# A change to a kernel

A Trainium2 kernel in raw Bass. Each change is traced through the code before it is run; then its result is given, and at the end why.

## The inputs

From the reference program:

~~~python
D_MODEL = 1024
BATCH = 1
SEQ = 256
DEPTH = 1
CHUNK = 64
RWKV_HEAD_DIM = 64
RWKV_WIDTH = D_MODEL
RWKV_HEADS = RWKV_WIDTH // RWKV_HEAD_DIM
CONV_WIDTH = D_MODEL
CONV_KERNEL = 31
DECAY_LORA = D_MODEL // 16
A_LORA = D_MODEL // 16
V_LORA = D_MODEL // 32
G_LORA = D_MODEL // 8
D_FF = -(-8 * D_MODEL // (3 * 256)) * 256
N_IN_COLS = 3 * RWKV_WIDTH + 2 * CONV_WIDTH + 2 * D_MODEL
RMS_EPS = 1e-6
LN_EPS = 1e-5
GN_EPS = 64e-5
DEPTH_2 = 2
N_MIXERS = 2
N_SSD = (DEPTH_2 + 1) // 2
N_FOX = DEPTH_2 // 2
EPS = 1e-6
SSD_EXPAND = 2
SSD_D_INNER = SSD_EXPAND * D_MODEL
SSD_HEAD_DIM = 64
SSD_HEADS = SSD_D_INNER // SSD_HEAD_DIM
SSD_GROUPS = 4
SSD_HPG = SSD_HEADS // SSD_GROUPS
SSD_STATE = 128
SSD_CONV = 4
SSD_CHUNK = 128
SSD_CONV_DIM = SSD_D_INNER + 2 * SSD_GROUPS * SSD_STATE
SSD_IN_DIM = SSD_D_INNER + SSD_CONV_DIM + SSD_HEADS
FOX_HEAD_DIM = 64
FOX_HEADS = D_MODEL // FOX_HEAD_DIM
FOX_D = FOX_HEADS * FOX_HEAD_DIM
FOX_IN_DIM = 4 * FOX_D + FOX_HEADS
def setup_inputs(seed=0):
    out = dict(first_inputs(seed))
    for name, value in second_inputs(seed + 1).items():
        if name != "x":
            out[name + "_2"] = value
    return out
def setup_inputs(seed=0):
    import zlib
    import numpy as np
    out = dict(_drawn_inputs(seed))
    spreads = {}
    factors = {'decay_w1': 4.08,
     'decay_w2': 4.126,
     'k_k': 2.744,
     'gn_b': 8.0,
     'conv_b': 4.208,
     'conv_ln_b': 8.0,
     'mix_norm_g_2': 6.533,
     'ffn_norm_g_2': 8.0,
     'ssd_conv_b_2': 7.052,
     'ssd_d_2': 145.309,
     'ssd_norm_g_2': 8.0,
     'fox_b_f_2': 12.407,
     'fox_q_norm_g_2': 88.845,
     'fox_k_norm_g_2': 34.262,
     'ffn_conv_b_2': 8.0,
     'final_norm_g_2': 22.673}
    for name, (base, spread) in spreads.items():
        noise = np.random.default_rng([zlib.crc32(name.encode()), seed]).standard_normal(out[name].shape)
        drawn = base * np.exp(spread * noise) if base else spread * noise
        out[name] = __import__('jax').numpy.asarray(drawn.astype(out[name].dtype))
    for name, factor in factors.items():
        out[name] = (out[name] * factor).astype(out[name].dtype)
    return out
~~~

## The kernel

This version passes the check below. Parts that the changes do not touch are left out, as marked.

~~~python
from contextlib import ExitStack
import concourse.bass as bass
from concourse import mybir
F32 = mybir.dt.float32
F32R = mybir.dt.float32r
ALU = mybir.AluOpType
ACT = mybir.ActivationFunctionType
AX_X = mybir.AxisListType.X
P = 128
T = 256
D = 1024
KC = D // P
# ... lines 13 to 16 left out
LOOKAHEAD = 3
# ... lines 18 to 23 left out
SSD_INNER, SSD_HEADS, SSD_GROUPS, SSD_TAPS = 2048, 32, 4, 4
SSD_Z, SSD_XBC = SSD_INNER // P, (SSD_INNER + 2 * SSD_GROUPS * P) // P
# ... lines 26 to 48 left out
def build(nc, a, out, stop=99, dump=None):
    ctx = ExitStack()
    with ctx:
        sems = {}
        def sem(name):
            if name not in sems:
                sems[name] = ctx.enter_context(nc.semaphore(name))
            return sems[name]
# ... lines 57 to 65 left out
        sub = sb("sub", [P, 12, T])
        arena_base = nc.sbuf_base
        pj = sb("pj", [P, 96, T])
        ident = sb("ident", [P, P])
        ones = sb("ones", [P, P])
# ... lines 71 to 76 left out
        eps = sb("eps", [P, 3])
# ... lines 78 to 84 left out
        d_skip = sb("d_skip", [P, SSD_Z])
        par_rows = params_of(a)
        col, n_rows = {}, 0
        for name, n, _ in par_rows:
# ... lines 89 to 107 left out
        tmp2 = sub[:, 0:8, :]
        lora_w, lora_a, lora_g = sub[0:64, 8, :], sub[0:64, 9, :], sub[:, 10, :]
# ... lines 110 to 114 left out
        flat_sub = sub[:, :, :].rearrange("p a b -> p (a b)")
# ... lines 116 to 124 left out
        g_tile = [sub[:, i, :] for i in (0, 1)]
        s_tile = [sub[:, i, :] for i in (2, 3)]
        u_tile = [sub[:, i, :] for i in (4, 5)]
        a_tile = [sub[:, i, :] for i in (6, 7)]
        c_tile = [sub[:, i, :] for i in (8, 9)]
        z_t, xbc, y_ssd = pj[:, 0:16, :], pj[:, 16:40, :], pj[:, 40:56, :]
# ... lines 131 to 139 left out
        conv_in = [sub[:, i, :] for i in range(4)]
        conv_sig = [sub[:, 4 + i, :] for i in range(4)]
        dt_z, dt_e, dt, acs = (sub[0:SSD_HEADS, i, :] for i in (8, 9, 10, 11))
        tok_heads = sb("tok_heads", [P, 5, SSD_HEADS])
        da_end, da_exp = small[:, 0:P], small[:, P:T]
        eab = sub[:, 0:8, :].rearrange("p a b -> p (a b)").rearrange("p (m l) -> p m l", l=P)
        b_tok = x_gain[:, 0:2, :].rearrange("p a b -> p (a b)").rearrange("p (g n) -> p g n", g=SSD_GROUPS)
        yz_hi = nc.alloc_sbuf_tensor_at("yz_hi", [P, SSD_Z, T], F32R, offset=arena_base + 56 * T * 4)
        yz_lo = nc.alloc_sbuf_tensor_at("yz_lo", [P, SSD_Z, T], F32R, offset=arena_base + 16 * T * 4)
# ... lines 149 to 161 left out
        pb = [ctx.enter_context(nc.psum_tensor(f"pb{i}", [P, 512], F32)) for i in range(8)]
# ... lines 163 to 181 left out
        L = {}
# ... lines 183 to 206 left out
        layer("ssd_out", k_split(a["ssd_w_out_2"][0], [8, 8], 2), [8, 8] * 2, k_split=2)
# ... lines 208 to 257 left out
        def pe_layer(pe, ly, hi, lo, in_ready, in_base, hook=None, after_first=None):
            def body(u, p, last):
# ... lines 260 to 263 left out
                for m in range(M_PER_UNIT):
# ... lines 265 to 267 left out
                    for k in range(nk):
# ... lines 269 to 273 left out
                        mm = pe.matmul(o, w_lo[m][:, k, :], hi[:, k0 + k, :], start=False, stop=final and k == nk - 1)
                    mm.then_inc(sem("block_done"), 1)
# ... lines 276 to 288 left out
        def dve_rest(dve, ly, u, p, m):
            s = (ly.u0 + p) % 2
            nk = ly.nkc[u] if isinstance(u, int) else KC
            dve.wait_ge(sem("w_hi_ready"), ly.item0 + M_PER_UNIT * u + m + 1)
            dve.tensor_tensor(w_lo[m][:, 0:nk, :], raw[s][:, 0:nk, m * P:(m + 1) * P], w_hi[m][:, 0:nk, :].bitcast(F32),
                              ALU.subtract).then_inc(sem("w_lo_ready"), 1)
        def ahead(split, eng, ly):
            for m in range(LOOKAHEAD):
                split(eng, ly, 0, 0, m)
        def split_next(split, eng, ly, nxt, u, p, m, last):
            if m + LOOKAHEAD < M_PER_UNIT:
                split(eng, ly, u, p, m + LOOKAHEAD)
            elif not last:
                split(eng, ly, u + 1, (p + 1) % 2, m + LOOKAHEAD - M_PER_UNIT)
            elif nxt:
                split(eng, nxt, 0, 0, m + LOOKAHEAD - M_PER_UNIT)
# ... lines 305 to 311 left out
        def dve_layer(dve, ly, out_block, hook=None, rest_last=False, nxt=None):
            def body(u, p, last):
                for m in range(M_PER_UNIT):
                    if not rest_last:
                        split_next(dve_rest, dve, ly, nxt, u, p, m, last)
# ... lines 317 to 319 left out
                    if rest_last:
                        split_next(dve_rest, dve, ly, nxt, u, p, m, last)
# ... lines 322 to 332 left out
            def go(self, ins):
                ins.then_inc(self.sem, 1)
                self.n += 1
            def sync(self):
                self.eng.wait_ge(self.sem, self.n)
            def link(self, ins):
                self.go(ins)
                self.sync()
# ... lines 341 to 359 left out
        STAGE = {"rk": 1, "v": 2, "lora_in": 2, "lora_out": 2, "ug": 3, "z": 3, "conv_out": 6, "rwkv_out": 6, "w_out": 6,
                 "up0": 7, "down0": 7, "ssd_z": 8, "ssd_xbc": 8, "ssd_dt": 8, "ssd_out": 8, "up1": 9, "down1": 9,
                 "fox_qk": 10, "fox_f": 10, "fox_vg": 10, "fox_out": 10, "up2": 11, "down2": 11}
        @block.sync
        def _(sp):
            sp.dma_start(x_tok, a["x"][0].rearrange("(c p) d -> p c d", p=P)).then_inc(sem("x_loaded"), 16)
            load_params(sp, range(1), "par_first", slice(0, None, 2))
            for ly in order:
# ... lines 368 to 390 left out
                if ly is order[0]:
                    for u in range(len(ly)):
                        if u == 2:
# ... lines 394 to 397 left out
                            for h in range(2):
                                for i, name in enumerate(("fox_q_norm_g_2", "fox_k_norm_g_2")):
                                    sp.dma_start(fox_g[64 * h:64 * h + 64, i:i + 1], a[name][0].rearrange("(d a) -> d a", a=1)).then_inc(sem("small_loaded"), 16)
                                sp.dma_start(d_skip[64 * h:64 * h + 64, :],
                                              a["ssd_d_2"][0].rearrange("(m t a) -> t a m", t=2, a=1)[h].broadcast_to([64, SSD_Z]), allow_slow_non_contiguous=True).then_inc(sem("small_loaded"), 16)
# ... lines 403 to 405 left out
            if stop < 12:
                sp.wait_ge(sem("small_loaded"), 16 * 9)
                sp.wait_ge(sem("dump_ready"), 1)
                sp.dma_start(dump[0], eval(dump[1], dict(x_res=x_res, pj=pj, sub=sub, slot=slot, lab_t=lab_t, rstd=rstd, mt=mt, bk=bk, R=R, K=K))).then_inc(sem("out_done"), 16)
# ... lines 410 to 416 left out
        def _(pool):
            ch = Chain(pool, "pool_chain")
            go, sync, link = ch.go, ch.sync, ch.link
            go(pool.memset(ident[:, :], 0.0))
# ... lines 421 to 424 left out
            go(pool.memset(ones[:, :], 1.0))
            for i, e in enumerate((RMS_EPS, LN_EPS, GN_EPS)):
                go(pool.memset(eps[:, i:i + 1], e))
            sync()
            link(pool.affine_select(out=ident[:, :], in_=ident[:, :], compare_op=ALU.not_equal, fill=1.0, base=0,
# ... lines 430 to 432 left out
            link(pool.tensor_tensor(later[:, :], ones[:, :], tri[:, :], ALU.subtract))
# ... lines 434 to 440 left out
            for b in range(4):
                rows = slice(32 * b, 32 * b + 32)
                link(pool.tensor_copy(g_mask[rows, 0:CHUNK], tri[rows, rows]))
                link(pool.tensor_tensor(g_mask[rows, CHUNK:2 * CHUNK], tri[rows, rows], ident[rows, rows], ALU.subtract))
# ... lines 445 to 461 left out
            for i, dst in enumerate((KK, A, G)):
                link(pool.tensor_tensor(slot(dst), xx, par_tiles_of("mu_wag", i), ALU.mult))
                pool.tensor_tensor(slot(dst), slot(dst), h, ALU.add).then_inc(sem("lora_x"), 1)
# ... lines 465 to 471 left out
            link(pool.tensor_tensor(v, v, tmp2, ALU.add))
# ... lines 473 to 482 left out
            def conv_tap(s):
# ... lines 484 to 487 left out
                if s:
                    pool.tensor_tensor(o, o, tap_prod[s % 2][:, 0:POOL_TILES, 0:T - s], ALU.add).then_inc(sem("tap_summed"), 1)
# ... lines 490 to 522 left out
            def xbc_silu(u, p, last):
                for m in range(M_PER_UNIT):
                    j = 4 * u + m
                    t = xbc[:, j, :] if isinstance(u, int) else pj[:, bass.ds(SSD_Z + j, 1), :].rearrange("p a b -> p (a b)")
# ... lines 527 to 554 left out
        def _(act):
# ... lines 556 to 558 left out
            def norm_in(n, between=None):
                name, o = NORMS[n]
                for k in range(KC):
                    act.wait_ge(sem("x_ready"), KC * n + k + 1)
                    act.activation(x_hi[:, k, :], x_res[:, k, :], ACT.Copy, scale=par_col(name, o + k)).then_inc(sem("x_hi_ready"), 1)
                if between:
                    between()
                for k in range(KC):
                    act.activation(sub[:, k, :], x_res[:, k, :], ACT.Square).then_inc(sem("sq_ready"), 1)
            def inverse_root(bank):
                link(act.activation(rs[:, :], pb[bank][:, 0:T], ACT.Ln, bias=eps[:, 0:1], scale=1.0 / D))
                act.activation(rstd[:, :], rs[:, :], ACT.Exp, scale=-0.5).then_inc(sem("rstd_ready"), 1)
# ... lines 571 to 574 left out
            norm_in(0, lambda: ahead(act_head, act, L["rk"]))
# ... lines 576 to 585 left out
            for f, (dst, bias) in enumerate(((W, "decay_w0"), (A, "a_0"), (G, None))):
                for j in range(4):
# ... lines 588 to 590 left out
                    if bias:
                        go(act.activation(slot(dst)[:, 2 * j, :], bank[:, 0:T], ACT.Sigmoid, bias=par_col(bias, 2 * j)))
                        act.activation(slot(dst)[:, 2 * j + 1, :], bank[:, T:2 * T], ACT.Sigmoid,
                                       bias=par_col(bias, 2 * j + 1)).then_inc(sem("lora_ready"), 1)
# ... lines 595 to 598 left out
            def prep(u, m):
                i = M_PER_UNIT * u + m
                if i == 0:
                    act.wait_ge(sem("kk_max"), 4)
                    link(act.activation(slot(TMP), slot(TMP), ACT.Ln))
                    act.activation(slot(TMP), slot(TMP), ACT.Exp, scale=-0.5).then_inc(sem("kk_root"), 1)
# ... lines 605 to 607 left out
            def decays(u, m):
                if (u, m) == (0, 0):
                    act.wait_ge(sem("cum_ready"), KC)
                    act.activation(slot(W), slot(TMP), ACT.Exp, scale=-EXP_MINUS_HALF).then_inc(sem("decay_ready"), 1)
                    act.wait_ge(sem("decay_ready"), 1)
                    act.activation(slot(TMP), slot(TMP), ACT.Exp, scale=EXP_MINUS_HALF).then_inc(sem("decay_ready"), 1)
            ahead(act_head, act, L["v"])
# ... lines 615 to 638 left out
            def tap_products(first, last):
                for s in range(first, min(last, CONV_TAPS)):
                    if s >= 3:
                        act.wait_ge(sem("tap_summed"), s - 2)
                    for k in range(POOL_TILES):
                        w = par_col("conv_dw", KC * (CONV_TAPS - 1 - s) + k)
                        if s == 0:
                            ins = act.activation(slot(GATE)[:, k, :], slot(U)[:, k, :], ACT.Identity, scale=w, bias=par_col("conv_b", k))
                        else:
                            ins = act.activation(tap_prod[s % 2][:, k, 0:T - s], slot(U)[:, k, 0:T - s], ACT.Copy, scale=w)
# ... lines 649 to 664 left out
            for c in range(NCHUNK):
# ... lines 666 to 679 left out
                if c == NCHUNK - 2:
# ... lines 681 to 683 left out
                    ahead(act_head, act, L["conv_out"])
            act.wait_ge(sem("ln_var"), 1)
            link(act.activation(rs[:, :], pb[6][:, 0:T], ACT.Ln, bias=eps[:, 1:2], scale=1.0 / D))
            act.activation(rs[:, :], rs[:, :], ACT.Exp, scale=-0.5).then_inc(sem("ln_root"), 1)
            for k in range(KC):
                act.wait_ge(sem("ln_ready"), k + 1)
                w, s = par_col("conv_ln_w", k), par_col("conv_ln_b", k)
                go(act.activation(slot(U)[:, k, :], slot(GATE)[:, k, :], ACT.Sigmoid, scale=w, bias=s))
                act.activation(slot(TMP)[:, k, :], slot(GATE)[:, k, :], ACT.Identity, scale=w, bias=s).then_inc(sem("ln_sig"), 1)
# ... lines 693 to 699 left out
            for b in range(4):
                act.activation(slot(TMP)[:, 2 * b:2 * b + 2, :], pb[b][:, :], ACT.Ln, bias=eps[:, 2:3], scale=1.0 / HEAD).then_inc(sem("gn_root"), 1)
            act.wait_ge(sem("gn_root"), 4)
            act.activation(slot(TMP), slot(TMP), ACT.Exp, scale=-0.5).then_inc(sem("gn_root"), 1)
            def y_heads(u, m):
                if (u, m) == (0, 1):
                    act.wait_ge(sem("pool_stages"), GN_ROOTED)
                    for k in range(KC):
                        act.activation(slot(R)[:, k, :], slot(R)[:, k, :], ACT.Identity, scale=par_col("gn_w", k),
                                       bias=par_col("gn_b", k)).then_inc(sem("gn_root"), 1)
# ... lines 710 to 722 left out
            def branch_squares(i, first, tiles):
                for k in tiles:
                    act.wait_ge(sem("evac_done"), first + k + 1 + BANKS)
                    act.activation(sub[:, k, :], tile(64 if i else 0, k), ACT.Square).then_inc(sem("osq_ready"), 1)
# ... lines 727 to 780 left out
                    z_sigmoids(u - 1)
            act_layer(act, L["ssd_z"], z_hook, nxt=L["ssd_xbc"])
            z_sigmoids(len(L["ssd_z"]) - 1)
            def xbc_hook(u, m):
                def tile_of(j):
                    return xbc[:, j, :] if isinstance(j, int) else pj[:, bass.ds(SSD_Z + j, 1), :].rearrange("p a b -> p (a b)")
                j = M_PER_UNIT * u + m
                act.wait_ge(sem("evac_done"), L["ssd_xbc"].evac0 + j + 1 + BANKS)
                act.activation(tile_of(j), conv_in[m], ACT.Identity, scale=par_col("ssd_conv_w_2", (SSD_TAPS - 1) * SSD_XBC + j),
                               bias=par_col("ssd_conv_b_2", j)).then_inc(sem("xbc_begun"), 1)
                if m == 1 and (not isinstance(u, int) or u):
                    xbc_sigmoids(u - 1)
            def xbc_sigmoids(u):
                for i in range(M_PER_UNIT):
                    j = M_PER_UNIT * u + i
                    act.wait_ge(sem("xbc_conv"), M_PER_UNIT + j + 1)
                    act.wait_ge(sem("xbc_ready"), j + 1)
                    t = xbc[:, j, :] if isinstance(u, int) else pj[:, bass.ds(M_PER_UNIT * (u + SSD_Z // M_PER_UNIT) + i, 1), :].rearrange("p a b -> p (a b)")
                    act.activation(conv_sig[i], t, ACT.Sigmoid).then_inc(sem("xbc_sig"), 1)
            act_layer(act, L["ssd_xbc"], xbc_hook, lead=2)
            xbc_sigmoids(len(L["ssd_xbc"]) - 1)
            act.wait_ge(sem("abs_ready"), 1)
            link(act.activation(dt_e, dt_e, ACT.Exp, scale=-1.0))
            act.wait_ge(sem("small_loaded"), 16 * 9)
            go(act.activation(heads_col[:, 3:4], heads_col[:, 1:2], ACT.Exp))
            act.activation(dt_e, dt_e, ACT.Ln, bias=1.0).then_inc(sem("log_ready"), 1)
            act.wait_ge(sem("acs_ready"), 2)
            go(act.activation(da_end, acs[:, 0:P], ACT.Exp, scale=-1.0, bias=acs[:, P - 1:P]))
            act.activation(da_exp, acs[:, P:T], ACT.Exp).then_inc(sem("da_ready"), 1)
            act.wait_ge(sem("xbc_ready"), M_PER_UNIT + SSD_XBC)
            for b in range(4):
                act.wait_ge(sem("eab_done"), b + 1)
                act.activation(eab[:, 4 * b:4 * b + 4, :].rearrange("p m l -> p (m l)"), pb[4 + b % 2][:, :], ACT.Copy).then_inc(sem("eab_ready"), 1)
            ahead(act_head, act, L["ssd_out"])
            act.wait_ge(sem("evac_done"), L["ssd_z"].evac1 + BANKS)
            def square(q):
                act.wait_ge(sem("yz_ready"), q + 1)
                if q >= 4:
                    act.wait_ge(sem("yz_sum"), q // 2 - 1)
                act.activation(sub[:, 2 * (q % 4):2 * (q % 4) + 2, :], y_ssd[:, 2 * q:2 * q + 2, :], ACT.Square).then_inc(sem("yz_sq"), 1)
            def root(g):
                act.wait_ge(sem("yz_sum"), g + 1)
                act.activation(sub[:, 8 + g, :], pb[4 + g][:, 0:T], ACT.Sqrt, bias=eps[:, 0:1], scale=1.0 / (4 * P)).then_inc(sem("yz_root"), 1)
            def yz_heads(g):
                for m in range(4 * g, 4 * g + 4):
                    act.wait_ge(sem("yn_ready"), m + 1)
                    act.activation(yz_hi[:, m, :], y_ssd[:, m, :], ACT.Copy).then_inc(sem("yz_hi_ready"), 1)
            for i in range(16):
                c, hq = divmod(i, 8)
                act.wait_ge(sem("bc_done"), i + 1)
                if i >= NATT:
                    act.wait_ge(sem("y_done"), i - NATT + 1)
                act.activation(att[i % NATT].rearrange("p h l -> p (h l)"), pb[i % 2][:, :], ACT.Exp).then_inc(sem("att_exp"), 1)
                if i == 0:
                    act.wait_ge(sem("eab_used"), 4)
                if i >= 11:
                    square(i - 11)
                if i == 14:
                    root(0)
            square(5)
            square(6)
            root(1)
            square(7)
            yz_heads(0)
            root(2)
            root(3)
            for g in range(1, 4):
                yz_heads(g)
            act_layer(act, L["ssd_out"], nxt=L["up1"])
            norm_in(3)
            norm_root(3)
            if stop <= 8:
                return
            ffn(1, L["up1"], L["down1"], L["fox_qk"])
            norm_in(4)
            norm_root(4)
            if stop <= 9:
                return
            def head_roots(i, t):
                act.wait_ge(sem("fox_sum"), i + 1)
                if i:
                    act.wait_ge(sem("qk_ready"), i)
                for b in range(4):
                    ins = act.activation(tmp2[:, 2 * b:2 * b + 2, :], pb[4 + b][:, :], ACT.Ln, bias=eps[:, 0:1], scale=1.0 / HEAD)
                    ins.then_inc(sem("fox_root"), 1)
                act.wait_ge(sem("fox_root"), 4 * (i + 1))
                act.activation(tmp2, tmp2, ACT.Exp, scale=-0.5).then_inc(sem("fox_rms"), 1)
# ... lines 868 to 878 left out
            ahead(act_head, act, L["fox_vg"])
            def k_norm(u, m):
                if (u, m) == (0, 0):
                    head_squares(1, k_t, L["fox_qk"].evac1)
                if (u, m) == (0, 2):
                    act.wait_ge(sem("abs_ready"), 2)
                    link(act.activation(dt_e[0:FOX_HEADS, :], dt_e[0:FOX_HEADS, :], ACT.Exp, scale=-1.0))
                    act.activation(dt_e[0:FOX_HEADS, :], dt_e[0:FOX_HEADS, :], ACT.Ln, bias=1.0).then_inc(sem("log_ready"), 1)
# ... lines 887 to 890 left out
            act.activation(gate_t, gate_t, ACT.Sigmoid).then_inc(sem("fox_gate"), 1)
            ahead(act_head, act, L["fox_out"])
            def o_head(k):
                act.wait_ge(sem("o_ready"), k + 1)
                act.activation(x_hi[:, k, :], o_fox[:, k, :], ACT.Copy).then_inc(sem("x_hi_ready"), 1)
            steps = 2 * FOX_HEADS
            for i in range(steps + 1):
                if i < steps:
                    n, s = (i % 2 + 1) * P, i % NS
                    act.wait_ge(sem("max_ready"), i + 1)
                    act.activation(sc[s][:, 0, 0:n], sc[s][:, 1, 0:n], ACT.Exp, bias=fox_stat[:, 2 * (i % 2), i // 2:i // 2 + 1],
                                   accum_out=fox_stat[:, 2 * (i % 2) + 1, i // 2:i // 2 + 1]).then_inc(sem("exp_ready"), 1)
                if i >= 1:
# ... lines 904 to 906 left out
                    act.activation(sc[s][:, 0, 0:n], sc[s][:, 0, 0:n], ACT.Copy,
                                   scale=fox_stat[:, 4 + j % 2, j // 2:j // 2 + 1]).then_inc(sem("p_ready"), 1)
# ... lines 909 to 919 left out
            for k in range(KC):
                act.wait_ge(sem("x_ready"), KC * 6 + k + 1)
                act.activation(sub[:, k, :], x_res[:, k, :], ACT.Square).then_inc(sem("sq_ready"), 1)
            norm_root(6)
        @block.vector
        def _(dve):
            ch = Chain(dve, "dve_chain")
            go, sync, link = ch.go, ch.sync, ch.link
            stt, tt, ts = dve.scalar_tensor_tensor, dve.tensor_tensor, dve.tensor_scalar
# ... lines 929 to 931 left out
            def norm_rest(n):
                name, o = NORMS[n]
                for k in range(KC):
                    dve.wait_ge(sem("x_hi_ready"), X_BASE[n] + k + 1)
                    stt(x_lo[:, k, :], x_res[:, k, :], par_col(name, o + k), x_hi[:, k, :].bitcast(F32),
# ... lines 937 to 953 left out
            ahead(dve_rest, dve, L["rk"])
# ... lines 955 to 968 left out
            def lerp(s, i):
                shift_less(mix_tmp, slot(s))
                for k in range(KC):
                    go(stt(slot(s)[:, k, :], mix_tmp[:, k, :], par_col("mu_rkv", KC * i + k), slot(s)[:, k, :], ALU.mult, ALU.add))
# ... lines 973 to 984 left out
            link(stt(slot(K), rate_tmp, 1.0, slot(K), ALU.add, ALU.mult))
            ahead(dve_rest, dve, L["v"])
# ... lines 987 to 989 left out
            for k in range(KC):
                go(stt(mix_tmp[:, k, :], slot(R)[:, k, :], par_col("r_k", k), slot(K)[:, k, :], ALU.mult, ALU.mult))
# ... lines 992 to 996 left out
            def prep(i):
# ... lines 998 to 1002 left out
                if i in (3, 4, 5, 6):
                    if i == 3:
                        dve.wait_ge(sem("lora_ready"), 12)
                    for k in (2 * (i - 3), 2 * (i - 3) + 1):
                        dve.tensor_tensor_scan(slot(TMP)[:, k, :], scan_mask[:, :], slot(W)[:, k, :], 0.0, ALU.mult,
                                               ALU.add).then_inc(sem("cum_ready"), 1)
                if i == 9:
                    dve.wait_ge(sem("decay_ready"), 1)
                    go(stt(chunks(KK)[:, :, 1:CHUNK], chunks(KK)[:, :, 1:CHUNK], -1.0, chunks(W)[:, :, 0:CHUNK - 1], ALU.mult, ALU.mult))
# ... lines 1012 to 1036 left out
            def substitute(first, last):
                for t in range(first, min(last, CHUNK)):
# ... lines 1039 to 1043 left out
                    link(dve.tensor_reduce(mt[:, 0:t, t], prod[:, 0:t, 0:t], AX_X, ALU.add))
# ... lines 1045 to 1053 left out
            def z_rest(j):
                dve_rest(dve, L["z"], j // M_PER_UNIT, j // M_PER_UNIT % 2, j % M_PER_UNIT)
# ... lines 1056 to 1076 left out
            def conv_taps(first, last):
                for s in range(first, min(last, CONV_TAPS)):
                    for k in range(POOL_TILES, KC):
                        w = par_col("conv_dw", KC * (CONV_TAPS - 1 - s) + k)
                        o, c = slot(GATE)[:, k, :], slot(U)[:, k, :]
                        if s == 0:
                            go(ts(o, c, w, par_col("conv_b", k), ALU.mult, ALU.add))
                        else:
                            go(stt(o[:, s:T], c[:, 0:T - s], w, o[:, s:T], ALU.mult, ALU.add))
# ... lines 1086 to 1098 left out
            def state_sum(c):
                dve.wait_ge(sem("s_done"), c + 1)
                for h in range(2):
                    rows = slice(64 * h, 64 * h + 64)
                    go(tt(state[rows, :, rows], state[rows, :, rows],
                          pb[6][rows, :].rearrange("k (m v) -> k m v", v=64), ALU.add))
# ... lines 1105 to 1111 left out
            for c in range(NCHUNK):
# ... lines 1113 to 1135 left out
                if c == NCHUNK - 2:
                    ahead(dve_rest, dve, L["conv_out"])
# ... lines 1138 to 1148 left out
            for b in range(4):
                yb = y[:, 2 * b:2 * b + 2, :].rearrange("p k t -> p (k t)")
                stt(yb, pb[b][:, :], -1.0 / HEAD, yb, ALU.mult, ALU.add).then_inc(sem("gn_centred"), 1)
# ... lines 1152 to 1166 left out
            def gn_steps(u, m):
                i = M_PER_UNIT * u + m
                if i == 2:
                    dve.wait_ge(sem("gn_root"), 4 + 1 + KC)
                    sync()
                    link(tt(y, y, slot(W), ALU.add))
# ... lines 1173 to 1181 left out
            def gate_rwkv(u, m):
# ... lines 1183 to 1185 left out
                tt(o, o, z, ALU.add).then_inc(sem("mix_in"), 1)
# ... lines 1187 to 1196 left out
            def post_norm(i, src, name):
                dve.wait_ge(sem("rstd_ready"), RSTD_BRANCH[i])
                n = ch.n
                for k in range(KC + 1):
                    if k < KC:
                        go(stt(tile(src, k), tile(src, k), par_col(name, k), rstd[:, :], ALU.mult, ALU.mult))
                    if k:
                        dve.wait_ge(sem("dve_chain"), n + k)
                        tt(x_res[:, k - 1, :], x_res[:, k - 1, :], tile(src, k - 1), ALU.add).then_inc(sem("x_ready"), 1)
# ... lines 1206 to 1213 left out
            def ffn(n, up, down, out_block, nxt=None):
# ... lines 1215 to 1232 left out
                def glu_conv(u):
                    for s in range(GLU_TAPS):
                        for m in range(2):
                            j = 2 * u + m
                            if s == 0:
                                dve.wait_ge(sem("evac_done"), up.evac0 + M_PER_UNIT * u + m + 1 + BANKS)
                                ins = ts(c_tile[m], g_tile[m], w(2, j), par_col("ffn_conv_b_2", (n - 1) * FC + j), ALU.mult, ALU.add)
                            else:
                                dve.wait_ge(sem("glu_step"), 4 * (len(up) * (n - 1) + u) + 2 * s + m - 1)
                                ins = stt(c_tile[m][:, s:T], g_tile[m][:, 0:T - s], w(2 - s, j), c_tile[m][:, s:T], ALU.mult, ALU.add)
# ... lines 1243 to 1245 left out
            def residual(u, m):
                x = x_res[:, M_PER_UNIT * u + m, :]
                ins = tt(x, x, pb[m][:, 0:T], ALU.add)
# ... lines 1249 to 1263 left out
            def xbc_tile(j):
                return xbc[:, j, :] if isinstance(j, int) else pj[:, bass.ds(SSD_Z + j, 1), :].rearrange("p a b -> p (a b)")
# ... lines 1266 to 1272 left out
            def xbc_taps(u, first):
                for s in range(1, SSD_TAPS):
                    for i in range(2):
# ... lines 1276 to 1279 left out
                            dve.wait_ge(sem("xbc_begun"), j + 1)
                        else:
                            dve.wait_ge(sem("xbc_step"), 8 * u + 2 * first + 2 * (s - 2) + i + 1)
                        stt(t[:, s:T], conv_in[m][:, 0:T - s], par_col("ssd_conv_w_2", (SSD_TAPS - 1 - s) * n_xbc + j), t[:, s:T],
                            ALU.mult, ALU.add).then_inc(sem("xbc_conv" if s == SSD_TAPS - 1 else "xbc_step"), 1)
            dve_layer(dve, ly, xbc_block, rest_last=True)
            dve.wait_ge(sem("narrow_done"), 1)
            dve.wait_ge(sem("small_loaded"), 16 * 9)
            link(tt(dt_z, pb[4][0:SSD_HEADS, 0:T], rstd[0:SSD_HEADS, :], ALU.mult))
            link(ts(dt_z, dt_z, heads_col[:, 0:1], None, ALU.add))
            stt(dt_e, dt_z, -1.0, dt_z, ALU.mult, ALU.max).then_inc(sem("abs_ready"), 1)
            dve.wait_ge(sem("log_ready"), 1)
            link(stt(dt, dt_z, 0.0, dt_e, ALU.max, ALU.add))
            link(ts(dt_z, dt, heads_col[:, 3:4], -1.0, ALU.mult, ALU.mult))
            for c in range(2):
                s = slice(c * P, c * P + P)
                dve.tensor_tensor_scan(acs[:, s], ones[0:SSD_HEADS, :], dt_z[:, s], 0.0, ALU.mult, ALU.add).then_inc(sem("acs_ready"), 1)
            for c in range(2):
                dve.wait_ge(sem("cb_done"), c + 1)
                tt(cbm[:, c], pb[6 + c][:, :].rearrange("p (g l) -> p g l", l=P),
                   tri[:, :].unsqueeze(1).broadcast_to([P, SSD_GROUPS, P]), ALU.mult).then_inc(sem("cbm_ready"), 1)
            dve.wait_ge(sem("b_turned"), 1)
            dve.tensor_copy(b_tok.rearrange("p g n -> p (g n)"), pb[5][:, :]).then_inc(sem("b_tok_ready"), 1)
            dve.wait_ge(sem("heads_turned"), 1)
            flat_heads = tok_heads[:, :, :].rearrange("p a h -> p (a h)")
            link(dve.tensor_copy(flat_heads, pb[4][:, 0:5 * SSD_HEADS]))
            dve.nop().then_inc(sem("heads_ready"), 1)
            for i in range(8):
                c, b = divmod(i, 4)
                dve.wait_ge(sem("xs_turned"), i + 1)
                tt(xdt[:, c, 512 * b:512 * b + 512].rearrange("p (h d) -> p h d", d=HEAD),
                   pb[6 + i % 2][:, :].rearrange("p (h d) -> p h d", d=HEAD),
                   tok_heads[:, 2 + c, 8 * b:8 * b + 8].unsqueeze(2).broadcast_to([P, 8, HEAD]), ALU.mult).then_inc(sem("xdt_ready"), 1)
            for g in range(SSD_GROUPS):
                dve.wait_ge(sem("st_done"), g + 1)
                dve.tensor_copy(st_ssd[:, 512 * g:512 * g + 512], pb[6 + g % 2][:, :]).then_inc(sem("st_ready"), 1)
            for b in range(4):
                dve.wait_ge(sem("yoff_done"), b + 1)
                dve.wait_ge(sem("eab_ready"), b + 1)
                tt(y_ssd[:, 4 * b:4 * b + 4, P:T], pb[4 + b % 2][:, :].rearrange("p (m l) -> p m l", l=P),
                   eab[:, 4 * b:4 * b + 4, :], ALU.mult).then_inc(sem("eab_used"), 1)
            dve.wait_ge(sem("eab_used"), 4)
            for m in range(SSD_Z):
                go(stt(y_ssd[:, m, P:T], xbc[:, m, P:T], d_skip[:, m:m + 1], y_ssd[:, m, P:T], ALU.mult, ALU.add))
            sync()
            ahead(dve_rest, dve, L["ssd_out"])
            def yz_norm(g):
                dve.wait_ge(sem("yz_root"), g + 1)
                link(dve.reciprocal(sub[:, 8 + g, :], sub[:, 8 + g, :]))
                for m in range(4 * g, 4 * g + 4):
                    stt(y_ssd[:, m, :], y_ssd[:, m, :], par_col("ssd_norm_g_2", m), sub[:, 8 + g, :], ALU.mult, ALU.mult).then_inc(sem("yn_ready"), 1)
            for i in range(17):
                if i < 16:
                    c, hq = divmod(i, 8)
                    dve.wait_ge(sem("att_exp"), i + 1)
                    t = att[i % NATT]
                    tt(t, t, cbm[:, c, hq // 2, :].unsqueeze(1).broadcast_to([P, 4, P]), ALU.mult).then_inc(sem("att_ready"), 1)
                if i >= 1:
                    c, hq = divmod(i - 1, 8)
                    dve.wait_ge(sem("y_done"), i)
                    src = pb[2 + (i - 1) % 2][:, 0:T].rearrange("p (m l) -> p m l", l=P)
                    if c == 0:
                        for r in range(2):
                            m = 2 * hq + r
                            ins = stt(y_ssd[:, m, 0:P], xbc[:, m, 0:P], d_skip[:, m:m + 1], src[:, r, :], ALU.mult, ALU.add)
                            if r == 0:
                                go(ins)
                        ins.then_inc(sem("y_out_ssd"), 1)
                    else:
                        yy = y_ssd[:, 2 * hq:2 * hq + 2, :]
                        tt(yy[:, :, P:T], yy[:, :, P:T], src, ALU.add).then_inc(sem("y_out_ssd"), 1)
                        dve.wait_ge(sem("z_silu"), 4)
                        dve.wait_ge(sem("y_out_ssd"), i)
                        tt(yy, yy, z_t[:, 2 * hq:2 * hq + 2, :], ALU.mult).then_inc(sem("yz_ready"), 1)
                if i == 15:
                    yz_norm(0)
            for g in range(1, 4):
                yz_norm(g)
                for m in range(4 * g - 4, 4 * g if g < 3 else SSD_Z):
                    dve.wait_ge(sem("yz_hi_ready"), m + 1)
                    tt(yz_lo[:, m, :], y_ssd[:, m, :], yz_hi[:, m, :].bitcast(F32), ALU.subtract).then_inc(sem("yz_lo_ready"), 1)
            dve_layer(dve, L["ssd_out"], residual, nxt=L["up1"])
            norm_begin(3)
            if stop <= 8:
                return halt()
            ffn(1, L["up1"], L["down1"], residual, L["fox_qk"])
            norm_begin(4)
            if stop <= 9:
                return halt()
            dve.nop().then_inc(sem("fox_arena_free"), 1)
            nh = FOX_HEADS
            def norm_head(i):
                t, g = ((q_t, fox_g[:, 2:3]), (k_t, fox_g[:, 1:2]))[i]
                dve.wait_ge(sem("fox_rms"), i + 1)
                stt(t, t, g, tmp2, ALU.mult, ALU.mult).then_inc(sem("qk_ready"), 1)
            def qk_hook(u, m):
                if (u, m) == (0, 0):
                    gain_in(4)
                    go(ts(fox_g[:, 2:3], fox_g[:, 0:1], HEAD ** -0.5, None, ALU.mult))
                if (u, m) == (3, 2):
                    sync()
                    norm_head(0)
            dve_layer(dve, L["fox_qk"], scaled(lambda j: tile(0, j)), qk_hook)
            ahead(dve_rest, dve, L["fox_vg"])
            def vg_hook(u, m):
                if (u, m) == (0, 0):
                    dve.wait_ge(sem("narrow_done"), 2)
                    link(tt(dt_z[0:nh, :], pb[4][0:nh, 0:T], rstd[0:nh, :], ALU.mult))
                    link(ts(dt_z[0:nh, :], dt_z[0:nh, :], heads_col[0:nh, 2:3], None, ALU.add))
                    stt(dt_e[0:nh, :], dt_z[0:nh, :], -1.0, dt_z[0:nh, :], ALU.mult, ALU.max).then_inc(sem("abs_ready"), 1)
                if (u, m) == (1, 0):
                    dve.wait_ge(sem("log_ready"), 2)
                    link(stt(dt[0:nh, :], dt_z[0:nh, :], 0.0, dt_e[0:nh, :], ALU.min, ALU.subtract))
                    link(dve.tensor_tensor_scan(acs[0:nh, 0:P], ones[0:nh, :], dt[0:nh, 0:P], 0.0, ALU.mult, ALU.add))
                    link(dve.tensor_tensor_scan(acs[0:nh, P:T], ones[0:nh, :], dt[0:nh, P:T], acs[0:nh, P - 1:P], ALU.mult, ALU.add))
                    link(ts(cum_neg[0:nh, :], acs[0:nh, :], -1.0, None, ALU.mult))
# ... lines 1396 to 1407 left out
            ahead(dve_rest, dve, L["fox_out"])
# ... lines 1409 to 1412 left out
            for i in range(steps + 4):
                if i < steps:
# ... lines 1415 to 1419 left out
                    stt(sc[s][:, 1, 0:n], pb[score_banks[s]][:, 0:n], tok_heads[:, qc, h:h + 1], fox_mask[:, T - n:T],
                        ALU.add, ALU.add).then_inc(sem("masked"), 1)
                if 1 <= i <= steps:
                    h, qc = divmod(i - 1, 2)
                    dve.wait_ge(sem("exp_ready"), i)
                    dve.reciprocal(fox_stat[:, 4 + qc, h:h + 1], fox_stat[:, 2 * qc + 1, h:h + 1]).then_inc(sem("share_ready"), 1)
# ... lines 1426 to 1441 left out
                    dve.wait_ge(sem("fox_gate"), 1)
                    tt(o_fox[:, m, :], pb[4 + m % 2][:, 0:T], gate_t[:, m, :], ALU.mult).then_inc(sem("o_ready"), 1)
# ... lines 1444 to 1453 left out
            for k in range(KC):
                stt(tile(16, k), x_res[:, k, :], par_col("final_norm_g_2", k), rstd[:, :], ALU.mult, ALU.mult).then_inc(sem("y_ready"), 1)
# ... lines 1456 to 1462 left out
        def _(pe):
            mm = pe.matmul
            def sum_squares(n, bank=7):
                for k in range(KC):
                    pe.wait_ge(sem("sq_ready"), KC * n + k + 1)
                    ins = mm(pb[bank][:, 0:T], ones[:, :], sub[:, k, :], start=k == 0, stop=k == KC - 1)
                ins.then_inc(sem("ssq_done"), 1)
            def head_sums(src, bank0=4):
                for k in range(KC):
                    ins = mm(pb[bank0 + k // 2][:, T * (k % 2):T * (k % 2) + T], blk[:, :], src[:, k, :], start=True, stop=True)
                return ins
            def feature_sums(o, src):
                for k in range(KC):
                    ins = mm(o, ones[:, :], src[:, k, :], start=k == 0, stop=k == KC - 1)
                return ins
            def turn(o, i):
                n = i.shape[0]
                return pe.transpose(o, i, ident[0:n, 0:n])
# ... lines 1481 to 1504 left out
            for i, (c, n, src) in enumerate(((0, 64, KK), (64, 64, A), (128, 128, G))):
                pe.wait_ge(sem("lora_x"), i + 1)
                for k in range(KC):
                    ins = mm(pb[4 + i][0:n, 0:T], raw[s][:, k, c:c + n], slot(src)[:, k, :], start=k == 0, stop=k == KC - 1)
# ... lines 1509 to 1512 left out
            for f, (rows, src) in enumerate(((64, lora_w), (64, lora_a), (128, lora_g))):
                pe.wait_ge(sem("lora_mid"), 3)
                for j in range(4):
# ... lines 1516 to 1518 left out
                    for m in (2 * j, 2 * j + 1):
                        ins = mm(pb[4 + i % 3][:, T * (m % 2):T * (m % 2) + T], w2[0:rows, D * f + P * m:D * f + P * m + P], src,
# ... lines 1521 to 1525 left out
            def bonus_sums(u, m):
                if M_PER_UNIT * u + m == 1:
                    pe.wait_ge(sem("dve_stages"), BONUS_MADE)
                    for k in range(KC):
                        ins = mm(pb[4][0:RWKV_HEADS, 0:T], head_sel[:, k, :], mix_tmp[:, k, :], start=k == 0, stop=k == KC - 1)
                    ins.then_inc(sem("bonus_done"), 1)
            pe_layer(pe, L["v"], x_hi, x_lo, "x_lo_ready", X_BASE[0], bonus_sums)
            def lower_products(u, m):
# ... lines 1534 to 1536 left out
                for c in range(NCHUNK):
                    if c >= 2:
                        pe.wait_ge(sem("lab_ready"), c - 1)
                    for h in range(RWKV_HEADS):
                        k, rows = h // 2, slice(64 * (h % 2), 64 * (h % 2) + 64)
                        ins = mm(pb[4 + 2 * (h % 2) + c % 2][0:CHUNK, CHUNK * k:CHUNK * k + CHUNK], bk[rows, k, c, 1, :],
# ... lines 1543 to 1547 left out
            def z_blocks(first, last):
                ly = L["z"]
                for j in range(first, min(last, len(ly) * M_PER_UNIT)):
# ... lines 1551 to 1554 left out
                    for k in range(KC):
                        mm(z_bank(j), w_hi[m][:, k, :], x_hi[:, k, :], start=k == 0, stop=False)
                        mm(z_bank(j), w_hi[m][:, k, :], x_lo[:, k, :], start=False, stop=False)
                        ins = mm(z_bank(j), w_lo[m][:, k, :], x_hi[:, k, :], start=False, stop=k == KC - 1)
# ... lines 1559 to 1561 left out
            def chunk_products(c):
# ... lines 1563 to 1568 left out
                for h in range(RWKV_HEADS):
                    m, rows = h // 2, slice(64 * (h % 2), 64 * (h % 2) + 64)
                    ins = mm(pb[h % 2][64:128, 64 * m:64 * m + 64], bk[rows, m, c, :, :].rearrange("p j s -> p (j s)"),
# ... lines 1572 to 1596 left out
            for c in range(NCHUNK):
# ... lines 1598 to 1603 left out
                for h in range(RWKV_HEADS):
                    mm(pb[4 + h // 8][0:CHUNK, 64 * (h % 8):64 * (h % 8) + 64], g_buf[q][0:CHUNK, h, CHUNK:2 * CHUNK],
                       uv[q][0:CHUNK, 64 * h:64 * h + 64], start=h % 8 == 0, stop=False, skip_group_check=True)
                pe.wait_ge(sem("state_ready"), c + 1)
                for m in range(KC):
                    ins = mm(pb[4 + m // 4][0:CHUNK, P * (m % 4):P * (m % 4) + P], slot(KK)[:, m, t], state[:, m, :],
# ... lines 1610 to 1615 left out
                for m in range(KC):
                    ins = mm(pb[7][:, CHUNK * m:CHUNK * m + CHUNK], state[:, m, :], slot(R)[:, m, t],
# ... lines 1618 to 1628 left out
                for h in range(RWKV_HEADS):
                    ins = mm(pb[4 + h // 8][0:CHUNK, 64 * (h % 8):64 * (h % 8) + 64], lab_t[:, 16 * c + h, :],
# ... lines 1631 to 1640 left out
                if c + 1 < NCHUNK:
                    z_out(Z_EARLY + Z_CHUNK * (c + 1))
                    for h in range(RWKV_HEADS):
                        ins = mm(pb[6][64 * (h % 2):64 * (h % 2) + 64, 64 * (h // 2):64 * (h // 2) + 64],
                                 bk_t[q][:, 64 * h:64 * h + 64], uv[q][:, 64 * h:64 * h + 64], start=True, stop=True)
                    ins.then_inc(sem("s_done"), 1)
                for h in range(RWKV_HEADS):
                    ins = mm(pb[7][64 * (h % 2):64 * (h % 2) + 64, CHUNK * (h // 2):CHUNK * (h // 2) + CHUNK],
# ... lines 1649 to 1653 left out
            for h in range(RWKV_HEADS):
                m = h // 2
                ins = mm(pb[4 + m // 2][64 * (h % 2):64 * (h % 2) + 64, T * (m % 2):T * (m % 2) + T],
                         ident[0:RWKV_HEADS, h:h + 1].broadcast_to([RWKV_HEADS, 64]), bonus, start=True, stop=True)
# ... lines 1658 to 1669 left out
            def post_squares(i):
                for k in range(KC):
                    pe.wait_ge(sem("osq_ready"), KC * i + k + 1)
                    ins = mm(pb[7][:, 0:T], ones[:, :], sub[:, k, :], start=k == 0, stop=k == KC - 1)
# ... lines 1674 to 1682 left out
            def narrow_product(ly, n, nth):
# ... lines 1684 to 1686 left out
                for k in range(KC):
                    ins = mm(pb[4][0:n, 0:T], raw[s][:, k, 0:n], x_gain[:, k, :], start=k == 0, stop=k == KC - 1)
# ... lines 1689 to 1693 left out
            for c in range(2):
                t = slice(P * c, P * c + P)
                for g in range(SSD_GROUPS):
                    ins = mm(pb[6 + c][:, P * g:P * g + P], xbc[:, 16 + g, t], xbc[:, 20 + g, t], start=True, stop=True)
                ins.then_inc(sem("cb_done"), 1)
            for g in range(SSD_GROUPS):
                ins = turn(pb[5][:, P * g:P * g + P], xbc[:, 16 + g, 0:P])
# ... lines 1701 to 1706 left out
            for i in range(8):
# ... lines 1708 to 1710 left out
                for r in range(4):
                    ins = turn(pb[6 + i % 2][:, P * r:P * r + P], xbc[:, 4 * b + r, P * c:P * c + P])
# ... lines 1713 to 1715 left out
            def on_head(o, h, src):
                return mm(o, ident[0:SSD_HEADS, h:h + 1].broadcast_to([SSD_HEADS, o.shape[0]]), src, start=True, stop=True)
# ... lines 1718 to 1726 left out
            for g in range(SSD_GROUPS):
                if g >= 2:
                    pe.wait_ge(sem("st_ready"), g - 1)
                mm(pb[6 + g % 2][:, :], b_tok[:, g, :], xdt_end[:, 512 * g:512 * g + 512], start=True, stop=True).then_inc(sem("st_done"), 1)
            pe.wait_ge(sem("eab_ready"), 4)
            for b in range(4):
# ... lines 1733 to 1735 left out
                for m in range(4 * b, 4 * b + 4):
                    ins = mm(pb[4 + b % 2][:, P * (m % 4):P * (m % 4) + P], st_ssd[:, P * m:P * m + P], xbc[:, 20 + b, P:T], start=True, stop=True)
                ins.then_inc(sem("yoff_done"), 1)
            pe.wait_ge(sem("evac_done"), L["ssd_xbc"].evac1 + BANKS)
            def group_squares(g):
                pe.wait_ge(sem("yz_sq"), 2 * (g + 1))
                for m in range(4):
                    ins = mm(pb[4 + g][:, 0:T], ones[:, :], sub[:, 4 * (g % 2) + m, :], start=m == 0, stop=m == 3)
                ins.then_inc(sem("yz_sum"), 1)
            for i in range(17):
                if i < 16:
# ... lines 1747 to 1750 left out
                    mm(pb[i % 2][:, :], later[:, :], seg[i % 2], start=True, stop=True).then_inc(sem("bc_done"), 1)
                if i >= 1:
# ... lines 1753 to 1757 left out
                    for r in range(4):
                        h = 4 * hq + r
                        ins = mm(pb[2 + j % 2][64 * (h % 2):64 * (h % 2) + 64, P * (r // 2):P * (r // 2) + P],
# ... lines 1761 to 1767 left out
            pe_layer(pe, L["ssd_out"], yz_hi, yz_lo, "yz_lo_ready", 0)
# ... lines 1769 to 1791 left out
                    ins.then_inc(sem("cq_turned"), 1)
                if (u, m) == (2, 3):
                    pe.wait_ge(sem("cq_ready"), 1)
                    for i in range(4):
                        for r in range(4):
                            t = 4 * (i % 2) + r
                            ins = turn(pb[4 + i][:, P * r:P * r + P], v_t[:, t, P * (i // 2):P * (i // 2) + P])
                        ins.then_inc(sem("v_fox_turned"), 1)
            pe_layer(pe, L["fox_vg"], x_hi, x_lo, "x_lo_ready", X_BASE[4], vg_products)
            pe.wait_ge(sem("evac_done"), L["fox_vg"].evac1 + BANKS)
            pe.wait_ge(sem("qk_ready"), 2)
            pe.wait_ge(sem("v_fox_ready"), 4)
            steps = 2 * FOX_HEADS
            for i in range(steps + 4):
                if i < steps:
                    h, qc = divmod(i, 2)
                    m, rows, n = h // 2, slice(64 * (h % 2), 64 * (h % 2) + 64), (qc + 1) * P
                    bank = pb[score_banks[i % NS]]
                    if i >= NS:
                        pe.wait_ge(sem("masked"), i - NS + 1)
                    mm(bank[:, 0:n], q_t[rows, m, P * qc:P * qc + P], k_t[rows, m, 0:n], start=True, stop=False)
                    mm(bank[:, 0:n], ident[0:FOX_HEADS, h:h + 1].broadcast_to([FOX_HEADS, P]), cum_neg[0:FOX_HEADS, 0:n],
                       start=False, stop=True).then_inc(sem("score_done"), 1)
                if 3 <= i < steps + 3:
                    j = i - 3
                    pe.wait_ge(sem("p_ready"), j + 1)
                    if j >= 2:
                        pe.wait_ge(sem("pt_ready"), j - 1)
                    for b in range(j % 2 + 1):
                        ins = turn(pb[2 + j % 2][:, P * b:P * b + P], sc[j % NS][:, 0, P * b:P * b + P])
                    ins.then_inc(sem("turned"), 1)
                if i >= 4:
                    j = i - 4
                    h, qc = divmod(j, 2)
                    m = h // 2
                    pe.wait_ge(sem("pt_ready"), j + 1)
                    if m >= 2:
                        pe.wait_ge(sem("o_ready"), m - 1)
                    for b in range(qc + 1):
                        ins = mm(pb[4 + m % 2][64 * (h % 2):64 * (h % 2) + 64, P * qc:P * qc + P],
                                 v_tok[:, b, 64 * h:64 * h + 64], pt[j % NS][:, P * b:P * b + P], start=b == 0, stop=b == qc)
                    ins.then_inc(sem("pv_done"), 1)
            pe_layer(pe, L["fox_out"], x_hi, x_lo, "x_lo_ready", X_BASE["fox"])
            if stop <= 10:
                return
            pe_layer(pe, L["up2"], x_hi, x_lo, "x_lo_ready", X_BASE[5], after_first=lambda: sum_squares(5))
            pe_layer(pe, L["down2"], act_hi, act_lo, "act_lo_ready", FC * 2)
            sum_squares(6)
            for i in range(4):
                c, b = divmod(i, 2)
                pe.wait_ge(sem("y_ready"), 4 * b + 4)
                for r in range(4):
                    ins = turn(pb[3 + i][:, P * r:P * r + P], tile(16, 4 * b + r)[:, P * c:P * c + P])
                ins.then_inc(sem("x_turned"), 1)
def kernel(**inputs):
    import numpy as _np
    import concourse.bacc as _bacc
    from concourse import mybir as _mybir
    from concourse.bass_utils import run_bass_kernel_spmd as _run
    nc = _bacc.Bacc("TRN2", target_bir_lowering=False, num_devices=1)
    arrays, args = {}, {}
    for name, value in inputs.items():
        v = _np.ascontiguousarray(value)
        if v.size == 0:
            continue
        arrays[f"in_{name}_dram"] = v
        args[name] = nc.dram_tensor(f"in_{name}_dram", v.shape, _mybir.dt.from_np(v.dtype), kind="ExternalInput").ap()
    out = nc.dram_tensor("out_0_dram", (1, T, D), F32, kind="ExternalOutput").ap()
    build(nc, args, out)
    r = _run(nc, [arrays], core_ids=[0])
    return r.results[0]["out_0_dram"]
~~~

## The check

Each version is built for the chip and then run in the instruction-level simulator with its race detector on. The run must end, and the outputs must be finite and agree with the reference within bounds. A version can fail by a data race, a semaphore race, a deadlock, NaN or inf, wrong values, a read of memory that it has not written, or a refusal by the build. The simulator fills memory that was never written with NaN and refuses most reads of bytes that still belong to an earlier tile.

## Change 1, to the kernel above

~~~diff
--- before.py
+++ after.py
@@ -1831,6 +1831,8 @@
                         ins = mm(pb[4 + m % 2][64 * (h % 2):64 * (h % 2) + 64, P * qc:P * qc + P],
                                  v_tok[:, b, 64 * h:64 * h + 64], pt[j % NS][:, P * b:P * b + P], start=b == 0, stop=b == qc)
                     ins.then_inc(sem("pv_done"), 1)
+                    for _ in range(1):
+                        mm(pb[4 + m % 2][:, T:T+P], ones[:, :], ident[:, :], start=True, stop=True)
             pe_layer(pe, L["fox_out"], x_hi, x_lo, "x_lo_ready", X_BASE["fox"])
             if stop <= 10:
                 return
~~~

### Trace

1. The diff has one hunk, in the TensorE program, at the end of the `if i >= 4:` branch of the fox attention loop. After `ins.then_inc(sem("pv_done"), 1)` it adds one `mm(pb[4 + m % 2][:, T:T+P], ones[:, :], ident[:, :], start=True, stop=True)` per step. It touches PSUM bank 4 or 5, columns 256 to 383, all 128 partitions, and reads `ones` and `ident`. No semaphore is added and no wait is added.

2. Are the operands legal? `ones` and `ident` are `[P, P]` from `sb`, and `mm(..., ones[:, :], ...)` and `ident[0:FOX_HEADS, ...]` are already TensorE operands. The output is 128 columns at offset 256 of a `[P, 512]` F32 bank, ending at 384, so it stays inside one 2 KiB bank. Both sources were filled by the pool's memset and select long before. Nothing here is refused or unwritten.

3. Do the clears of `start=True` damage sums? By the Trainium skill's PSUM page, a first matmul clears the written bits, not the data, of the whole bank in the quadrants written. First trip: i=4, j=0, h=0, qc=0, m=0. The product `b=0` is both start and stop, then the added matmul runs. Next i=5, j=1, qc=1: `b=0` starts, `b=1` accumulates, and only then comes the added one. No group in bank 4 is open across the added matmul, since each head's columns and rows are opened and closed inside one step. MATMULs complete in program order, so the data of columns 0 to 255 survive. Values are not altered by this route.

4. Does anyone need columns 256 to 383 of banks 4 and 5? The vector read is `tt(o_fox[:, m, :], pb[4 + m % 2][:, 0:T], gate_t[:, m, :], ALU.mult)`, columns 0 to 255. The definition of `score_banks` is left out, so whether it names these banks is not visible; the loop's own use of them for `pv` makes it unlikely. No byte of a visible live result is overwritten.

5. Is the added write ordered with that vector read of the same bank? Trace m=0: heads 0 and 1, j=0,1,2,3, so `pv_done` reaches 4 when the products of j=3 at i=7 complete. The wait in front of the vector read is among the left-out lines; any wait it could make for the products is met by `pv_done` = 4 at the most, because the increment sits on the last product, not on the added matmul. TensorE then issues the added matmul into bank 4 with no wait between. So from `pv_done` = 4 on, VectorE may read bank 4, all four quadrants, while TensorE writes bank 4, all four quadrants.

6. Could some other wait close it? `pe.wait_ge(sem("o_ready"), m - 1)` applies for m >= 2 and guards the earlier read: at j=8, m=2, it waits for `o_ready` 1, the read of m=0. That orders later writes after the old read, but the added matmul of j=3 lies in front of it. In the other direction, waiting for `pv_done` 5 would cover the j=3 extra by program order, but j=4 is a later step, and at the last pair, m=7, j=31, no further `pv_done` exists. There, `pv_done` stops at 32 and the added write into bank 5 follows the last increment, so no count of `pv_done` covers it.

7. Does disjointness of columns matter? The PSUM page says that a TensorE write and a VectorE read in one bank and quadrant at once collide whichever columns they touch, and that the hardware raises an error instead of stalling; it asks for guarding by bank. The middle trip m=3, j=15 gives the same picture in bank 5. The added matmul directly follows the signalling one, so overlap with the woken vector read is the natural timing.

8. Remaining places: the semaphores keep their counts, since the extra matmul increments none, so neither deadlock nor a semaphore race arises. The following `pe_layer` on `fox_out` comes after on the same queue, in program order.

9. Weighing: values, memory and counts stay sound. The fault met first is the unordered pair on bank 4: the added matmul after `pv_done` against the `o_fox` read of `pb[4 + m % 2]`. The forecast is a PSUM bank conflict reported as a data race; the remaining doubt is whether the check compares only bytes, as the columns do not overlap.

Verdict before the run: it fails with a data race (chance of passing: 24 in 100).

### Result

The version failed with a data race.

~~~text
PsumBankConflict: PSUM bank conflict (core 0): DVE READ(pb4) and the earlier PE WRITE(pb4) both use PSUM bank 4, partitions 0-31, and nothing orders them: the earlier instruction is PE instruction #8710 and engine DVE is only synchronized with PE instructions through #8709.
Prior Instruction I-16403 :  PE Matmult out=[dt.float32@pb4_set+256:[[512, 128], [1, 128]]] in=[dt.float32@ident_set:[[128, 128], [1, 128]], dt.float32@ones_set:[[128, 128], [1, 128]]] start_tensor_calc=True stop_tensor_calc=True tile_size=(128, 128) tile_position=(0, 0) 
Current Instruction I-6482 : DVE TensorTensor wait:S[fox_gate]>=1 out=[dt.float32@pj_set+18432:[[24576, 128], [1, 256]]] in=[dt.float32@pb4_set:[[512, 128], [1, 256]], dt.float32@pj_set+6144:[[24576, 128], [1, 256]]] op=AluOpType.mult  update:S[o_ready]++1
~~~

## Trying a fix

Steps 5 and 7 found it: PE #8710 is the added matmul (`pb4_set+256`), the DVE read is `o_fox`'s, and #8709 is the product that carries `pv_done`. The increment must sit on the step's last matmul, which covers both writes without a new count.

~~~diff
--- before.py
+++ after.py
@@ -1831,7 +1831,7 @@
                         ins = mm(pb[4 + m % 2][64 * (h % 2):64 * (h % 2) + 64, P * qc:P * qc + P],
                                  v_tok[:, b, 64 * h:64 * h + 64], pt[j % NS][:, P * b:P * b + P], start=b == 0, stop=b == qc)
+                    for _ in range(1):
+                        ins = mm(pb[4 + m % 2][:, T:T+P], ones[:, :], ident[:, :], start=True, stop=True)
                     ins.then_inc(sem("pv_done"), 1)
-                    for _ in range(1):
-                        mm(pb[4 + m % 2][:, T:T+P], ones[:, :], ident[:, :], start=True, stop=True)
             pe_layer(pe, L["fox_out"], x_hi, x_lo, "x_lo_ready", X_BASE["fox"])
             if stop <= 10:
~~~

Matmuls complete in order, so `pv_done` now covers the products and the added write, the last step's too. It still rises once per step. Reuse of a bank stays behind the `o_ready` wait. The added `start=True` clears bits, not data, and `head_sums` already starts two column ranges of one bank that are read together. The remaining doubt is a left-out user of banks 4 and 5. Chance of passing: 93 in 100.

The patched version passed the check.

The run confirms the cause and the patch, though the patched version was not run on a chip. The patch cures the fault: the vector read is ordered behind the added write as well, and nothing of the change is given up except that write's overlap with the read. That the wait in front of the read counts `pv_done` rests on left-out lines. The printed code shows no other place to mend.

## Why change 1 failed

The rule comes from the Trainium skill's PSUM page, and the check enforces it: two engines may not use one bank and quadrant at once, whichever columns they touch. Before the change, the increment of `pv_done` sat on the last TensorE write of each step, and the `o_ready` wait kept the next use of the bank behind the vector read.

A chip could go wrong too. The page measured TensorE writes against VectorE reads, disjoint columns included: the hardware raises `PSUM_COLLISION`, and colliding reads mostly return wrong data. Whether the two overlap on a given run was not tested.

The trace in hindsight. Steps 5 and 7 decided it, and they hold in the count of events and in the rule. Step 5 overstates one point: the exact wait in front of the vector read is left out, so `pv_done` = 4 "at the most" was assumed, and step 6 itself allows that a wait for 5 would cover the added matmul of j=3. The message shows that the real wait does not cover the added matmul that it names. Step 4's view of `score_banks` rested on left-out lines; the patched version keeps the added write to the same columns and passed, which bears out that no live result is overwritten there. The closing doubt of step 9, whether the check compares only bytes, is settled: it goes by bank.

To carry over. When a matmul is added after the one that carries the semaphore increment, check whether another engine woken by that increment uses the same PSUM bank and quadrant with no other wait that covers the added matmul; separate columns do not order or protect the two.
